# A change to a kernel

A Trainium2 kernel in Tile for eight cores. Each change is traced through the code before it is run; then its result is given, and at the end why.

## The inputs

From the reference program:

~~~python
D_MODEL = 1024
BATCH = 1
SEQ = 1024
DEPTH = 2
GRID_W = 64
CTX_LEN = 256
CHUNK = 128
WINDOW = 128
HEAD_DIM = 64
N_GROUPS = 4
GROUP_WIDTH = D_MODEL // N_GROUPS
MIX_WIDTH = N_GROUPS * GROUP_WIDTH
N_HEADS = GROUP_WIDTH // HEAD_DIM
N_KV_HEADS = N_HEADS // 2
KV_WIDTH = N_KV_HEADS * HEAD_DIM
IN_SPLITS = (2 * GROUP_WIDTH, GROUP_WIDTH,
             GROUP_WIDTH, GROUP_WIDTH, GROUP_WIDTH, GROUP_WIDTH,
             GROUP_WIDTH, KV_WIDTH, KV_WIDTH, GROUP_WIDTH,
             GROUP_WIDTH, KV_WIDTH, KV_WIDTH, GROUP_WIDTH)
IN_WIDTH = 11 * GROUP_WIDTH + 4 * KV_WIDTH
ROPE_BASE = 10000.0
RMS_EPS = 1e-6
ATTN_SCALE = HEAD_DIM ** -0.5
NEG_INF = -1e30
kernel_name = 'hybrid_parallel_group_flow_block'
_drawn_inputs = setup_float32
def setup_float32(seed: int = 0) -> dict:
    key = jax.random.key(0)
    ks = jax.random.split(key, 20)
    f32 = jnp.float32
    nrm = lambda k, shape, s: jax.random.normal(k, shape, f32) * s
    base_rate = jnp.asarray(np.log(-np.log(1.0 - 2.0 ** (-5.0 - np.arange(N_HEADS)))), f32)
    return {
        'x': nrm(ks[0], (BATCH, SEQ, D_MODEL), 1.0),
        'c': nrm(ks[1], (BATCH, D_MODEL), 1.0),
        'ctx': nrm(ks[2], (BATCH, CTX_LEN, D_MODEL), 1.0),
        'c_ctx': nrm(ks[3], (D_MODEL,), 1.0),
        'norm_gain': 1.0 + nrm(ks[4], (DEPTH, D_MODEL), 0.02),
        'w_mod': nrm(ks[5], (DEPTH, D_MODEL, 3 * D_MODEL), 0.5 * D_MODEL ** -0.5),
        'b_mod': nrm(ks[6], (DEPTH, 3 * D_MODEL), 0.01),
        'w_in': nrm(ks[7], (DEPTH, D_MODEL, IN_WIDTH), D_MODEL ** -0.5),
        'w_out': nrm(ks[8], (DEPTH, MIX_WIDTH, D_MODEL), MIX_WIDTH ** -0.5),
        'mlp_mix': nrm(ks[9], (DEPTH, N_HEADS, CHUNK, CHUNK), CHUNK ** -0.5),
        'mlp_bias': 1.0 + nrm(ks[10], (DEPTH, N_HEADS, CHUNK), 0.1),
        'ret_decay_fwd': base_rate + nrm(ks[11], (DEPTH, N_HEADS), 0.05),
        'ret_decay_bwd': base_rate + nrm(ks[12], (DEPTH, N_HEADS), 0.05),
        'ret_norm': 1.0 + nrm(ks[13], (DEPTH, N_HEADS, HEAD_DIM), 0.02),
        'attn_q_norm': 1.0 + nrm(ks[14], (DEPTH, HEAD_DIM), 0.02),
        'attn_k_norm': 1.0 + nrm(ks[15], (DEPTH, HEAD_DIM), 0.02),
        'swa_q_norm': 1.0 + nrm(ks[16], (DEPTH, HEAD_DIM), 0.02),
        'swa_k_norm': 1.0 + nrm(ks[17], (DEPTH, HEAD_DIM), 0.02),
        'swa_sink': nrm(ks[18], (DEPTH, N_HEADS), 0.5),
    }
def setup_float32(seed=0):
    import zlib
    import numpy as np
    out = dict(_drawn_inputs(seed))
    spreads = {}
    factors = {'norm_gain': 8.0,
     'b_mod': 5.959,
     'mlp_bias': 5.8,
     'ret_norm': 52.703,
     'attn_q_norm': 8.0,
     'attn_k_norm': 8.0,
     'swa_q_norm': 8.0,
     'swa_k_norm': 8.0,
     'swa_sink': 8.0}
    for name, (base, spread) in spreads.items():
        noise = np.random.default_rng([zlib.crc32(name.encode()), seed]).standard_normal(out[name].shape)
        drawn = base * np.exp(spread * noise) if base else spread * noise
        out[name] = jnp.asarray(drawn.astype(out[name].dtype))
    for name, factor in factors.items():
        out[name] = (out[name] * factor).astype(out[name].dtype)
    return out
def setup_inputs():
    return {k: jnp.asarray(v).astype(jnp.bfloat16) for k, v in setup_float32(0).items()}
~~~

## The kernel

This version passes the check below. Parts that the changes do not touch are left out, as marked.

~~~python
import numpy as np
import concourse.bass as bass
from concourse import mybir
from concourse.kernels.custom_comms.mesh import tile_mesh_allgather_device
F32 = mybir.dt.float32
BF = mybir.dt.bfloat16
I32 = mybir.dt.int32
HP = mybir.dt.float16
AF = mybir.ActivationFunctionType
OP = mybir.AluOpType
AX = mybir.AxisListType
ALL = ("core_a", "core_b", "hbm")
GROUPS = [list(range(8))]
ORDERED = {mybir.EngineType.PE, mybir.EngineType.DVE, mybir.EngineType.Activation, mybir.EngineType.Pool}
EPS = 1e-6
# ... lines 16 to 25 left out
def _tables():
# ... lines 27 to 31 left out
    for c in range(8):
# ... lines 33 to 35 left out
        pos = 128 * c + i
# ... lines 37 to 48 left out
        V = np.zeros((8, 2))
# ... lines 50 to 69 left out
        hp.append(np.concatenate([np.asarray(a, np.float64) for a in cols], 1))
        q = p[:, None]
        k = i[None, :]
        NEG = -1e30
        pn = np.where(k >= q, 0, NEG) if c > 0 else np.full((128, 128), NEG)
# ... lines 75 to 109 left out
        self.read = {}
# ... lines 111 to 114 left out
        self.last = None
# ... lines 116 to 131 left out
        self.last = eng
# ... lines 133 to 172 left out
    def tile(self, *a, **k):
        if self.est.active:
            if self.era != self.est.era:
                self.hist, self.era = [], self.est.era
            self.est.t0 = max(self.est.t0, self.ready(1))
        t_ = self.pool.tile(*a, **k)
        if self.est.active:
            self.hist.append(t_.tensor.name)
        return t_
def kernel(tc, ins, outs):
# ... lines 183 to 193 left out
    with es:
        P = lambda name, bufs=1, **k: es.enter_context(tc.tile_pool(name=name, bufs=bufs, **k))
        cst = P("cst")
        wcp = P("wcp", 13)
        wop = P("wop", 1)
        big = P("bigsb")
        wk = P("wk", 1)
        pbk = P("pbk", 3, space=bass.MemoryType.PSUM)
        ppj = P("ppj", 2, space=bass.MemoryType.PSUM)
        ppr = P("ppr", 2, space=bass.MemoryType.PSUM)
        pacc = P("pacc", 1, space=bass.MemoryType.PSUM)
        est = Estimate()
        V, S, G, T = (
# ... lines 207 to 209 left out
        pbk, ppj = Banks(pbk, 3, est), Banks(ppj, 2, est)
# ... lines 211 to 215 left out
        S.dma_start(out=cb[:], in_=d_cb[:, :])
        wmod = [cst.tile([128, 8, 384], BF, name=f"wmod{l}", tag="wmod") for l in range(2)]
        nc.sync.dma_start(out=wmod[0][:], in_=ins["w_mod"][0].rearrange("(k p) n -> p k n", p=128))
        xn = cst.tile([128, 1024], BF, name="xn")
        S.dma_start(out=xn[:], in_=ins["x"][0])
        cxn = cst.tile([32, 1024], BF, name="cxn")
        S.dma_start(out=cxn[:], in_=ins["ctx"][0])
        ch = cst.tile([128, 322], HP, name="ch")
        S.dma_start(out=ch[:], in_=d_ch[:, :])
# ... lines 225 to 234 left out
        wout = [None, None]
# ... lines 236 to 252 left out
        def load_wout(l, gate=None):
            wout[l] = wop.tile([128, 8, 1024], BF, name="wo")
# ... lines 255 to 262 left out
        S.dma_start(out=hpt[:], in_=d_hp[bass.ds(pid, 1), :, :].rearrange("o p n -> (o p) n"))
        decb = cst.tile([128, 2, 2, 4], BF, name="decb")
        G.dma_start(out=decb[:, 0], in_=ins["ret_decay_fwd"][:, :].partition_broadcast(128))
        G.dma_start(out=decb[:, 1], in_=ins["ret_decay_bwd"][:, :].partition_broadcast(128))
        sinkb = cst.tile([128, 2, 4], BF, name="sinkb")
        G.dma_start(out=sinkb[:], in_=ins["swa_sink"][:, :].partition_broadcast(128))
        mixn = [cst.tile([128, 4, 128], BF, name=f"mixn{l}") for l in range(2)]
        G.dma_start(out=mixn[0][:], in_=ins["mlp_mix"][0].rearrange("h i j -> i h j"))
        mixc = cst.tile([32, 4, 128], BF, name="mixc")
        off = (pid % 4) * 32
        G.dma_start(out=mixc[:], in_=ins["mlp_mix"][0][:, bass.ds(off, 32), :].rearrange("h i j -> i h j"))
# ... lines 274 to 283 left out
        G.dma_start(out=mkt[:], in_=d_mk[bass.ds(pid, 1), :, :].rearrange("o p n -> (o p) n"))
        G.dma_start(out=mixn[1][:], in_=ins["mlp_mix"][1].rearrange("h i j -> i h j"))
        idb, onerow, hsel, oneb = cb[:, 0:128], cb[:, 128:256], cb[:, 256:258], cb[:, 258:259]
        idh, roth, sel, delr = ch[:, 0:128], ch[:, 128:256], ch[:, 256:320], ch[:, 320:322]
# ... lines 288 to 294 left out
        ssq = cst.tile([128, 2], F32, name="ssq")
        V.memset(ssq[:], 1.0)
        ssh = cst.tile([128, 2], F32, name="ssh")
        kaug, vctx, qaug, qpad = {}, {}, {}, {}
        for ty, nk in (("g", 10), ("s", 5)):
# ... lines 300 to 306 left out
        def late_memsets(gate):
            def ms(ap, v):
# ... lines 309 to 319 left out
        C1 = 322
        mine1 = {ty: big.tile([128, C1], HP, name="mine1" + ty) for ty in ("g", "s")}
        for ty in ("g", "s"):
            G.memset(mine1[ty][:, 128:258], 2.0)
        nhalf = cst.tile([128, 1], F32, name="nhalf")
        G.memset(nhalf[:], -0.5)
        pows = []
        def rsqp(ps, n, scale, nm):
            x_ = wk.tile([128, n], F32, name="px" + nm)
            V.tensor_scalar(out=x_[:], in0=ps, scalar1=scale, scalar2=EPS, op0=OP.mult, op1=OP.add)
            h_ = wk.tile([128, n], HP, name="ph" + nm)
            pows.append(G.tensor_tensor(out=h_[:], in0=x_[:], in1=nhalf[:].to_broadcast([128, n]), op=OP.pow))
            return h_
        def rsqn(ps, n, scale, nm, fill=()):
# ... lines 334 to 353 left out
        psA = ppj.tile([128, 22], BF, name="pj")
        T.transpose(psA[:], rowsA[:], idb[0:22, 0:22])
        th0 = cst.tile([128, 16], F32, name="th0")
        S.activation(th0[:], psA[:, 0:16], AF.Tanh, scale=0.5)
        cond = cst.tile([128, 2, 8], HP, name="cond")
        V.scalar_tensor_tensor(
            out=cond[:].rearrange("p a b -> p (a b)"), in0=th0[:], scalar=1.0, in1=psA[:, 0:16], op0=OP.add, op1=OP.mult
        )
        bmodT = cst.tile([128, 6], F32, name="bmodT")
        V.tensor_copy(out=bmodT[:], in_=psA[:, 16:22])
        def mod_mv(l, dst):
            ps = ppj.tile([128, 6], F32, name="pj")
            for t in range(3):
                for kt in range(8):
                    T.matmul(
                        ps[:, 2 * t : 2 * t + 2], lhsT=wmod[l][:, kt, 128 * t : 128 * t + 128], rhs=cond[:, :, kt],
                        start=kt == 0, stop=kt == 7,
                    )
            return V.scalar_tensor_tensor(
                out=dst, in0=ps[:].rearrange("p (t c) -> p t c", c=2), scalar=0.5,
                in1=bmodT[:, 3 * l : 3 * l + 3].unsqueeze(2).to_broadcast([128, 3, 2]), op0=OP.mult, op1=OP.add,
            )
        mm0 = cst.tile([128, 3, 2], F32, name="mm0")
        gate0 = mod_mv(0, mm0[:])
        evmod = cst.tile([128, 8, 6], F32, name="evmod")
        tile_mesh_allgather_device(
            tc, evmod[:], mm0[:].rearrange("p a b -> p (a b)"), "R p f -> S p R f", replica_groups=GROUPS
# ... lines 381 to 389 stand in the diff
        V.tensor_copy(out=vB[:], in_=psB[:])
        qgain = cst.tile([128, 2, 2], F32, name="qgain")
        for ty in range(2):
            V.tensor_scalar(
                out=qgain[:, ty], in0=vB[:, 16 + 4 * ty : 18 + 4 * ty], scalar1=0.125 * 0.375, scalar2=None, op0=OP.mult
            )
        rgain = cst.tile([128, 4], F32, name="rgain")
        V.tensor_scalar(out=rgain[:], in0=vB[:, 24:28], scalar1=0.5 * 0.375, scalar2=None, op0=OP.mult)
        kgain = cst.tile([128, 2, 2], F32, name="kgain")
        for ty in range(2):
            V.tensor_scalar(
                out=kgain[:, ty], in0=vB[:, 18 + 4 * ty : 20 + 4 * ty], scalar1=0.375, scalar2=None, op0=OP.mult
# ... lines 402 to 409 left out
        def setup_common(gate):
            S.activation(lgrow[:], decb[:], AF.Exp)
            after(V.tensor_scalar(out=lgrow[:], in0=lgrow[:], scalar1=-1.0, scalar2=None, op0=OP.mult), gate)
            for hh in range(2):
                sl = slice(64 * hh, 64 * hh + 64)
# ... lines 415 to 462 left out
        def setup_mix(l):
            pm = ppj.tile([128, 4, 128], BF, name="pj")
            for h in range(4):
                T.transpose(pm[:, h], mixn[l][:, h], idb)
# ... lines 467 to 471 left out
        def setup_ctx():
            dct = wk.tile([128, 2, 4, 32], F32, name="dct")
            dc2 = wk.tile([128, 2, 4, 32], F32, name="dc2")
            for dd, pos, dst in ((1, cposb, dct), (0, cposf, dc2)):
                for cc in range(2):
                    G.tensor_tensor(
                        out=dst[:, cc], in0=pos[:, cc].unsqueeze(1).to_broadcast([128, 4, 32]),
                        in1=lgrow[:, dd, 0, :].unsqueeze(2).to_broadcast([128, 4, 32]), op=OP.mult,
                    )
            G.tensor_tensor(out=dct[:], in0=dct[:], in1=dc2[:], op=OP.add)
            dts["c"] = dct
        def finish_ctx():
            S.activation(Dc[:], dts["c"][:], AF.Exp)
            pm = ppj.tile([128, 4, 32], BF, name="pj")
            for h in range(4):
# ... lines 487 to 554 stand in the diff
                nv = 2 if width == 160 else 1
                pc = ppj.tile([128, n, nv, 2], F32, name="pj")
                for m in range(n):
                    for v in range(nv):
                        T.matmul(pc[:, m, v], lhsT=zs[:, m, 32 * v : 32 * v + 128], rhs=hsel, start=True, stop=True)
                r_ = rsqn(pc[:].rearrange("p a b c -> p (a b c)"), n * nv * 2, 1.0 / 64, nm)
                return r_[:].rearrange("p (a b c) -> p a b c", a=n, b=nv)
            def head_bc(r_, m0, n, width):
                pr = ppj.tile([128, n, width], F32, name="pj")
                for m in range(n):
                    for hh in range(2):
                        sl = slice(64 * hh, 64 * hh + 64)
                        T.matmul(
                            pr[sl, m, 0:128], lhsT=r_[:, m0 + m, 0, hh : hh + 1].to_broadcast([128, 64]), rhs=idh,
                            start=True, stop=True,
                        )
                        if width == 160:
                            T.matmul(
                                pr[sl, m, 128:160], lhsT=r_[:, m0 + m, 1, hh : hh + 1].to_broadcast([128, 64]),
                                rhs=idh[:, 96:128], start=True, stop=True,
                            )
                return pr
            def rope(zb, t1, n, width, nm):
                p3 = ppj.tile([128, n, width], F32, name="pj")
# ... lines 579 to 586 left out
            def sig(name, delay=0.0):
                sigs[name] = est.chain + delay
            def rel():
                slots.append(est.chain)
# ... lines 591 to 639 left out
                pc = ppj.tile([128, n, nv, 2], F32, name="pj")
# ... lines 641 to 648 left out
            def head_bc(r_, m0, n, width):
                pr = ppj.tile([128, n, width], F32, name="pj")
# ... lines 651 to 665 left out
                p3 = ppj.tile([128, 2, width], F32, name="pj")
# ... lines 667 to 681 left out
                psk = ppr.tile([128, 2, 160], F32, name="pr")
# ... lines 683 to 693 left out
                psv = ppr.tile([128, 320], F32, name="pr")
# ... lines 695 to 737 left out
                psq = ppr.tile([128, 2, NQ], F32, name="pr")
# ... lines 739 to 777 left out
            def ret_kv():
                yield from wait_w(1024)
                yield "slot"
                psr = ppr.tile([128, 2, 160], F32, name="pr")
# ... lines 782 to 789 left out
                psr = ppr.tile([128, 320], F32, name="pr")
# ... lines 791 to 804 left out
                pt = ppj.tile([128, 2, 128], HP, name="pj")
# ... lines 806 to 815 left out
                    psm = ppr.tile([128, 320], F32, name="pr")
# ... lines 817 to 821 left out
                pstt = ppj.tile([128, 2, 2, 128], F32, name="pj")
# ... lines 823 to 834 left out
                sig("ev2", 3.5 if last else 5.0)
                yield
                if not last:
                    load_wout(0, ex2)
                    wload(wmod[1][:], ins["w_mod"][1].rearrange("(k p) n -> p k n", p=128))
                    sig("wmod", 14.0)
                if last:
                    yield "slot"
                    psm = ppr.tile([128, 320], F32, name="pr")
# ... lines 844 to 846 left out
                    rel()
                sig("vN")
            if not last:
                evmod1 = cst.tile([128, 8, 6], F32, name="evmod1")
            def next_mod():
                yield "wmod"
                yield "cvd", 1
                mm1 = cst.tile([128, 3, 2], F32, name="mm1")
                mod_mv(1, mm1[:])
                yield
# ... lines 857 to 862 stand in the diff
                    yield f"w{a}"
            ctxc = wk.tile([128, 4, 256], HP, name="ctxc")
            def gather(ty):
                ci, kl = (0, 8) if ty == "g" else (1, 3)
                yield "ev" + ty
                for n, c0 in ((0, 258), (1, 290)):
                    V.tensor_copy(
                        out=ctxc[:, ci + 2 * n].rearrange("p (r i) -> p r i", r=8), in_=ev1[ty][:, :, c0 : c0 + 32]
                    )
                if ty == "g":
                    for g in range(2):
                        sl = slice(64 * g, 64 * g + 64)
                        G.tensor_copy(
                            out=kaug["g"][g][sl, 0:1024].rearrange("p (r i) -> p r i", r=8), in_=ev1["g"][sl, :, 0:128]
                        )
                else:
                    for n, dl in ((0, 7), (2, 1)):
                        slot = (pid + dl) % 8
                        for g in range(2):
                            sl = slice(64 * g, 64 * g + 64)
                            G.tensor_copy(
                                out=kaug["s"][g][sl, 128 * n : 128 * n + 128],
                                in_=ev1["s"][sl, bass.ds(slot, 1), 0:128].rearrange("p o i -> p (o i)"),
                            )
                        G.tensor_copy(
                            out=vswa[:, n // 2].rearrange("p g d -> p (g d)"),
                            in_=ev1["s"][:, bass.ds(slot, 1), 128:258].rearrange("p o i -> p (o i)"),
                        )
                for g in range(2):
                    sl = slice(64 * g, 64 * g + 64)
                    G.tensor_copy(out=kaug[ty][g][sl, kl * 128 : kl * 128 + 256], in_=ctxc[sl, ci])
                yield None, 1
                pv = ppj.tile([128, 2, 128], HP, name="pj")
                for cc in range(2):
                    T.transpose(pv[:, cc], ctxc[:, 2 + ci, 128 * cc : 128 * cc + 128], idh)
                S.activation(
                    vctx[ty][:, :, :, 0:64], pv[:].rearrange("p c (g d) -> p c g d", g=2), AF.Copy
# ... lines 900 to 904 left out
                    return ev1["g"][:, t, 128 + 65 * g : 193 + 65 * g] if t < 8 else vctx["g"][:, t - 8, g]
                if t >= 3:
                    return vctx["s"][:, t - 3, g]
                return mine1["s"][:, 128 + 65 * g : 193 + 65 * g] if t == 1 else vswa[:, t // 2, g]
# ... lines 909 to 916 stand in the diff
                yield "slot"
                ps = ppr.tile([128, 2, NQ], F32, name="pr")
                for a in range(2):
                    projT(ps[:, a], base + 128 * a, 0, NQ)
                    yield
                return ps
            def gate(nm, base):
                psg = yield from project(base)
                th = wk.tile([128, 2, NQ], F32, name="th" + nm, tag="th" if nm != "a" else "tha")
                S.activation(th[:], psg[:], AF.Tanh, scale=0.5)
                yield
                gt = wk.tile([128, 2, NQ], BF, name="gt" + nm)
                V.scalar_tensor_tensor(out=gt[:], in0=th[:], scalar=1.0, in1=psg[:], op0=OP.add, op1=OP.mult)
                gates[nm] = gt
                rel()
                sig("gate" + nm)
            def projections():
                psq = yield from project(768)
                S.activation(rqT[:], psq[:, :, 0:128], AF.Copy)
                if not last:
                    for hh in range(2):
                        sl = slice(64 * hh, 64 * hh + 64)
                        S.activation(rqpad[sl, :, hh, :], psq[sl, :, 128:160], AF.Copy)
                rel()
                sig("rq")
                psu = yield from project(0)
                yield from gelu2(ug[:], psu[:], [128, 2, NQ], "u")
                rel()
                yield from gate("a", 512)
                V.tensor_tensor(out=ug[:], in0=ug[:], in1=gates["a"][:], op=OP.mult)
                sig("ug")
            def gates_chain():
                for nm, base in (("r", 1536), ("g", 2304), ("s", 3072)):
                    yield from gate(nm, base)
            def own_mlp():
                yield "ug"
                yield "vN"
                yield "tables", 1
                psl = ppj.tile([128, 2, 2, 128], F32, name="pj")
                for a in range(2):
                    T.matmul(psl[:, a], lhsT=vN[:, 128 * a : 128 * a + 128], rhs=mixT[l][:, 2 * a : 2 * a + 2], start=True, stop=False)
                    T.matmul(psl[:, a], lhsT=onerow, rhs=biasr[l][:, 256 * a : 256 * a + 256], start=False, stop=True)
                for hh in range(2):
                    sl = slice(64 * hh, 64 * hh + 64)
                    V.scalar_tensor_tensor(
                        out=yT[sl, 0:2, 0:128], in0=psl[sl, :, hh], scalar=0.25, in1=ug[sl, :, 0:128], op0=OP.mult, op1=OP.mult
                    )
                sig("Ym")
                yield
            sks = {}
            accs = {}
            def maxima(ty):
# ... lines 969 to 983 left out
                            pbs = [pbk.tile([128, 512], F32, name="pb") for _ in range(2)]
# ... lines 985 to 993 left out
                        pbs = [pbk.tile([128, 512], F32, name="pb") for _ in range(2)]
# ... lines 995 to 1006 left out
                pbs = [pbk.tile([128, 2, 256], F32, name="pb") for _ in range(2)]
# ... lines 1008 to 1019 left out
                pn = ppj.tile([128, 4, 128], F32, name="pj")
# ... lines 1021 to 1031 left out
            def attend(ty):
# ... lines 1033 to 1043 left out
                pes = []
                for t in range(nk):
                    pb = pbk.tile([128, 512], F32, name="pb")
                    msk = ty == "s" and t in (0, 2)
                    for g in range(2):
                        T.matmul(
                            pb[:, 256 * g : 256 * g + 256], lhsT=kaug[ty][g][:, 128 * t : 128 * t + 128],
                            rhs=qaug[ty][g][:].rearrange("p r i -> p (r i)"), start=not msk or g == 0, stop=not msk,
                            skip_group_check=True,
                        )
                    if msk:
                        mo = 256 + 64 * t
                        T.matmul(
                            pb[:].rearrange("p (a i) -> p a i", a=4), lhsT=idb,
                            rhs=mkt[:, mo : mo + 128].unsqueeze(1).to_broadcast([128, 4, 128]), start=False, stop=True,
                            skip_group_check=True,
# ... lines 1060 to 1082 left out
                yi = 4 if ty == "g" else 6
                py = ppj.tile([128, 2, 128], BF, name="pj")
# ... lines 1085 to 1089 left out
            def ctx_attend(ty):
                yi = 4 if ty == "g" else 6
                kp = ctxc[:, 0 if ty == "g" else 1]
                qf = qpad[ty][:].rearrange("p g r i -> p (g r i)")
                pc = ppj.tile([128, 256], F32, name="pj")
# ... lines 1095 to 1106 left out
                ps2 = ppj.tile([128, 2, 128], F32, name="pj")
# ... lines 1108 to 1113 left out
                pacx = ppj.tile([128, 2, 65], F32, name="pj")
# ... lines 1115 to 1120 left out
                for g in range(2):
                    sl = slice(64 * g, 64 * g + 64)
                    if ty == "s":
                        V.scalar_tensor_tensor(
                            out=recc[sl], in0=skc[sl], scalar=2.0, in1=pacx[sl, g, 64:65], op0=OP.mult, op1=OP.add
# ... lines 1126 to 1130 left out
                V.tensor_tensor(out=rm[:], in0=delr, in1=recc[:].to_broadcast([128, 2]), op=OP.mult)
                yoc = wk.tile([128, 2, 64], HP, name="yoc" + ty)
                for g in range(2):
                    sl = slice(64 * g, 64 * g + 64)
                    V.tensor_tensor(
                        out=yoc[sl], in0=pacx[sl, g, 0:64].unsqueeze(1).to_broadcast([64, 2, 64]),
                        in1=rm[sl].unsqueeze(2).to_broadcast([64, 2, 64]), op=OP.mult,
                    )
                yield
                yield "gate" + ty, 1
# ... lines 1141 to 1147 stand in the diff
            scD = wk.tile([128, 4, 128], HP, name="scD")
            c2c = wk.tile([128, 6, 256], BF, name="c2c")
            def ret_scores():
                pscs = [pbk.tile([128, 2, 128], F32, name="pb") for _ in range(2)]
                for a in range(2):
                    for hh in range(2):
                        sl = slice(64 * hh, 64 * hh + 64)
                        T.matmul(pscs[hh][:, a], lhsT=rkT[sl, a, 0:128], rhs=rqT[sl, a], start=True, stop=True)
                for hh in range(2):
                    V.tensor_tensor(
                        out=scD[:].rearrange("p (a b) i -> p b a i", b=2)[:, hh], in0=pscs[hh][:],
                        in1=Dm[l][:].rearrange("p (a b) i -> p b a i", b=2)[:, hh], op=OP.mult,
                    )
                sig("scd")
                yield
            def retention():
                n2 = 4 if last else 6
# ... lines 1165 to 1169 left out
                for e_, r0, r1 in ((G, 0, 5), (V, 5, 8)):
                    e_.tensor_tensor(
# ... lines 1172 to 1179 left out
                    ptc = ppj.tile([128, 4, 128], BF, name="pj")
# ... lines 1181 to 1200 left out
                    pc = ppj.tile([128, 2, 4, 32], F32, name="pj")
# ... lines 1202 to 1211 left out
                pL = ppj.tile([128, 4, 64], F32, name="pj")
# ... lines 1213 to 1218 left out
                pS = ppj.tile([128, 2, 2, 128], F32, name="pj")
# ... lines 1220 to 1228 left out
                pry = ppj.tile([128, 2, 2, 128], F32, name="pj")
# ... lines 1230 to 1236 left out
                ry = wk.tile([128, 2, NQ], F32, name="ry")
                rs = wk.tile([128, 2, NQ], BF, name="rs")
                for hh in range(2):
                    sl = slice(64 * hh, 64 * hh + 64)
                    S.activation(ry[sl, :, 0:128], pry[sl, :, hh], AF.Copy)
                yield None, 1
                if not last:
                    prc = ppj.tile([128, 2, 2, 32], F32, name="pj")
# ... lines 1245 to 1247 left out
                    for hh in range(2):
                        sl = slice(64 * hh, 64 * hh + 64)
                        S.activation(ry[sl, :, 128:160], prc[sl, :, hh], AF.Copy)
                    yield None, 1
                V.tensor_tensor(out=rs[:], in0=ry[:], in1=ry[:], op=OP.mult)
                rr_ = head_rstd(rs, 2, NQ, "r")
                yield "gater"
                rg = wk.tile([128, 2, NQ], F32, name="rg")
                for a in range(2):
                    V.scalar_tensor_tensor(
                        out=rg[:, a], in0=ry[:, a], scalar=rgain[:, 2 * l + a : 2 * l + a + 1], in1=gates["r"][:, a],
                        op0=OP.mult, op1=OP.mult,
# ... lines 1260 to 1269 stand in the diff
                cv = []
                for cc in range(2):
                    pvc = ppj.tile([128, 2, 128], BF, name="pj")
                    for a in range(2):
                        T.transpose(pvc[:, a], c2c[:, 4 + a, 128 * cc : 128 * cc + 128], idb)
                    t_ = wk.tile([128, 2, 128], BF, name=f"cv{cc}")
                    S.activation(t_[:], pvc[:], AF.Copy)
                    cv.append(t_)
                    yield
                yield "ug", 1
                pml = ppj.tile([128, 2, 2, 32], F32, name="pj")
                for a in range(2):
                    for cc in range(2):
                        T.matmul(pml[:, a], lhsT=cv[cc][:, a], rhs=mixTc[:, cc, 2 * a : 2 * a + 2], start=cc == 0, stop=False)
                    T.matmul(pml[:, a], lhsT=onerow, rhs=biasc[:, 64 * a : 64 * a + 64], start=False, stop=True)
# ... lines 1285 to 1291 stand in the diff
            def gate_rows():
                for n in range(2):
                    pg = pbk.tile([128, 4, 128], F32, name="pb")
                    for ft in range(4):
                        T.matmul(
                            pg[:, ft], lhsT=gh[:, 4 * n + ft : 4 * n + ft + 1].to_broadcast([128, 128]), rhs=idh,
                            start=True, stop=True,
# ... lines 1299 to 1346 stand in the diff
                def part(n, ks):
                    for kt in ks:
                        T.matmul(
# ... lines 1350 to 1356 stand in the diff
                yield "Ys"
                for n in range(2):
                    part(n, (6, 7))
# ... lines 1360 to 1373 stand in the diff
                for g_ in gens:
                    yield from g_
            gh = wk.tile([128, 8], HP, name="gh")
            def early():
                est.active = False
                warm = pacc.tile([128, 4, 65], F32, name="acc")
                for _ in range(8):
                    nc.tensor.matmul(warm[:].rearrange("p a b -> p (a b)"), lhsT=idb, rhs=cb[:], start=True, stop=True)
                if not last:
                    late_memsets(rx_done)
                    setup_common(hT_done)
                    setup_kd(0)
                    setup_W(0)
                    setup_kd(1)
                    setup_W(1)
                    mask_W(0)
# ... lines 1390 to 1406 stand in the diff
                setup_mix(l)
                if not last:
                    yield None, 1
                    finish_ctx()
                sig("tables")
            def tables1():
                yield "tables"
                yield "redg"
                setup_dist(1)
            def qdecay():
                yield "rq"
                yield "tables"
                for d in range(2):
                    G.tensor_tensor(out=qfd[:, :, d], in0=rqT[:], in1=qd[l][:, :, d], op=OP.mult)
                sig("qfd", 1.4)
            est.reset()
            if not last:
                for a, t_ in zip(WIN_ORDER, (0, 0, 1.0, 3.0, 5.0, 7.0, 8.5, 10.0)):
                    sig(f"w{a}", t_)
            stages = [early(), keys(), query(0, "g"), query(1, "s"), gather("g"), gather("s")]
# ... lines 1427 to 1439 stand in the diff
            if not last:
# ... lines 1441 to 1447 stand in the diff
                evos = [big.tile([128, 8, 512], BF, name=f"evo{n}", tag="ev1g" if n == 0 else "ev2") for n in range(2)]
                with tc.collective(replica_groups=GROUPS, shared_outs=[e_[:] for e_ in evos], sems=2) as cc:
                    for n in range(2):
                        cc.remote_dma_broadcast_einops(evos[n][:], ons[n][:], remote_sem=cc.sems[n], repeat="R p f -> S p R f")
                    for n in range(2):
                        cc.wait_inc(cc.sems[n], 16, acquire=[evos[n][:]])
                for n in range(2):
                    cs = slice(512 * n, 512 * n + 512)
                    nc.sync.dma_start(out=out[0].rearrange("(r p) f -> p r f", p=128)[:, :, cs], in_=evos[n][:])
~~~

## The check

Each version is built for the chip and then run in the instruction-level simulator with its race detector on. The run must end, and the outputs must be finite and agree with the reference within bounds. A version can fail by a data race, a semaphore race, a deadlock, NaN or inf, wrong values, a read of memory that it has not written, or a refusal by the build. The simulator fills memory that was never written with NaN and refuses most reads of bytes that still belong to an earlier tile. Tile gives a tile its slot at its first write; tiles of one tag take their slots in the order in which the code first writes them, while other ready work may be reordered; a deadlock over slots is found when the kernel is built.

## Change 1, to the kernel above

~~~diff
--- before.py
+++ after.py
@@ -381,9 +381,9 @@
         )
         for n, a in enumerate(WIN_ORDER[1:8]):
             load_win(0, a, gate0 if n == 0 else None)
-        junk = wk.tile([128, 1024], BF, name="junk")
-        S.activation(junk[:], xn[:], AF.Square, accum_out=ssq[:, 0:1])
-        S.activation(junk[0:32, :], cxn[:], AF.Square, accum_out=ssq[0:32, 1:2])
+        junk = wk.tile([128, 1280], BF, name="junk")
+        S.activation(junk[:, 0:1024], xn[:], AF.Square, accum_out=ssq[:, 0:1])
+        S.activation(junk[0:32, 0:1024], cxn[:], AF.Square, accum_out=ssq[0:32, 1:2])
         psB = ppj.tile([128, 28], BF, name="pj")
         T.transpose(psB[:], rowsB[:], idb[0:28, 0:28])
         vB = cst.tile([128, 28], F32, name="vB")
@@ -487,68 +487,63 @@
                 T.transpose(pm[:, h], mixc[:, h], idb[0:32, 0:32])
             for cc in range(2):
                 V.tensor_scalar(out=mixTc[:, cc], in0=pm[:], scalar1=ind[:, cc : cc + 1], scalar2=None, op0=OP.mult)
-        xlat = xn
-        x1c = None
-        gateb = [big.tile([128, 1024], HP, name=f"gateb{l}", tag="gateb") for l in range(2)]
-        xcT = big.tile([128, 8, 32], BF, name="xcT")
+        gateb = {1: big.tile([128, 1024], HP, name="gateb")}
+        x1 = big.tile([128, 1024], HP, name="x1")
+        xT = big.tile([128, 8, 160], BF, name="xT")
+        x1T = big.tile([128, 8, 160], HP, name="x1T")
+        h1T = []
         for l in range(2):
             last = l == 1
             NQ = 128 if last else 160
             w = win[l]
             modv = evmod[:].rearrange("p r (t c) -> p (r t) c", c=2)
             if last:
-                V.tensor_tensor(out=ssq[:, 0:1], in0=ssh[:, 0:1], in1=ssh[:, 1:2], op=OP.add)
-                rx = rsqp(ssq[:, 0:1], 1, 1.0 / 1024, "x")
+                hT, KT = h1T[0], (0, 1, 2, 6, 7, 3, 4, 5)
             else:
                 rx = rsqp(ssq[:], 2, 1.0 / 1024, "x")
                 rx_done = pows[-1]
-            diag = wk.tile([128, 128], HP, name="diag")
-            V.tensor_tensor(out=diag[:], in0=idh, in1=rx[:, 0:1].to_broadcast([128, 128]), op=OP.mult)
-            pxs = [ppr.tile([128, 4, 128], F32, name="pr") for _ in range(2)]
-            px = lambda kt: pxs[kt // 4][:, kt % 4]
-            KT = (0, 4, 1, 5, 2, 6, 3, 7)
-            for kt in KT:
-                T.matmul(px(kt), lhsT=xlat[:, 128 * kt : 128 * kt + 128], rhs=diag[:], start=True, stop=True)
-            if not last:
+                diag = wk.tile([128, 128], HP, name="diag")
+                V.tensor_tensor(out=diag[:], in0=idh, in1=rx[:, 0:1].to_broadcast([128, 128]), op=OP.mult)
+                pxs = [ppr.tile([128, 4, 128], F32, name="pr") for _ in range(2)]
+                px = lambda kt: pxs[kt // 4][:, kt % 4]
+                KT = (4, 5, 6, 7, 0, 1, 2, 3)
+                for kt in KT:
+                    T.matmul(px(kt), lhsT=xn[:, 128 * kt : 128 * kt + 128], rhs=diag[:], start=True, stop=True)
                 pxc = ppj.tile([128, 8, 32], F32, name="pj")
-                xrc = wk.tile([128, 8, 32], F32, name="xrc")
+                xrc = wk.tile([128, 8, 32], HP, name="xrc")
                 diagc = wk.tile([32, 32], HP, name="diagc")
                 V.tensor_tensor(out=diagc[:], in0=idh[0:32, 0:32], in1=rx[0:32, 1:2].to_broadcast([32, 32]), op=OP.mult)
                 for kt in range(8):
                     T.matmul(pxc[:, kt], lhsT=cxn[:, 128 * kt : 128 * kt + 128], rhs=diagc[:], start=True, stop=True)
-                xsrc = pxc
-            else:
-                xsrc = xrc
-            Am = cst.tile([128, 8, 2], F32, name=f"Am{l}")
-            V.scalar_tensor_tensor(
-                out=Am[:], in0=modv[:, 8:16], scalar=1.0,
-                in1=vB[:, 8 * l : 8 * l + 8].unsqueeze(2).to_broadcast([128, 8, 2]), op0=OP.add, op1=OP.mult,
-            )
-            hT = wk.tile([128, 8, 160], HP, name="hT")
-            for kt in KT:
-                if kt >= 4:
-                    S.activation(
-                        hT[:, kt, 0:128], px(kt), AF.Identity, scale=Am[:, kt, 0:1], bias=modv[:, kt, 0:1]
-                    )
-                else:
-                    V.tensor_scalar(
-                        out=hT[:, kt, 0:128], in0=px(kt), scalar1=Am[:, kt, 0:1], scalar2=modv[:, kt, 0:1],
-                        op0=OP.mult, op1=OP.add,
-                    )
-            V.tensor_tensor(
-                out=xrc[:], in0=xsrc[:], in1=Am[:, :, 1].unsqueeze(2).to_broadcast([128, 8, 32]), op=OP.mult
-            )
-            hT_done = V.tensor_tensor(
-                out=hT[:, :, 128:160], in0=xrc[:], in1=modv[:, 0:8, 1].unsqueeze(2).to_broadcast([128, 8, 32]), op=OP.add
-            )
+                Am = cst.tile([128, 8, 2], F32, name=f"Am{l}")
+                V.scalar_tensor_tensor(
+                    out=Am[:], in0=modv[:, 8:16], scalar=1.0,
+                    in1=vB[:, 8 * l : 8 * l + 8].unsqueeze(2).to_broadcast([128, 8, 2]), op0=OP.add, op1=OP.mult,
+                )
+                hT = wk.tile([128, 8, 160], HP, name="hT")
+                xrl = wk.tile([128, 4, 128], HP, name="xrl")
+                for kt in range(4, 8):
+                    S.activation(hT[:, kt, 0:128], px(kt), AF.Identity, scale=Am[:, kt, 0:1], bias=modv[:, kt, 0:1])
+                V.tensor_tensor(
+                    out=xrc[:], in0=pxc[:], in1=Am[:, :, 1].unsqueeze(2).to_broadcast([128, 8, 32]), op=OP.mult
+                )
+                V.tensor_tensor(
+                    out=xrl[:], in0=pxs[0][:], in1=Am[:, 0:4, 0].unsqueeze(2).to_broadcast([128, 4, 128]), op=OP.mult
+                )
+                V.tensor_tensor(
+                    out=hT[:, :, 128:160], in0=xrc[:], in1=modv[:, 0:8, 1].unsqueeze(2).to_broadcast([128, 8, 32]), op=OP.add
+                )
+                hT_done = V.tensor_tensor(
+                    out=hT[:, 0:4, 0:128], in0=xrl[:], in1=modv[:, 0:4, 0].unsqueeze(2).to_broadcast([128, 4, 128]), op=OP.add
+                )
             def projT(dst, a, n0=0, n1=160):
                 b = max(o for o in WIN_ORDER if o <= a)
                 for kt in KT:
-                    T.matmul(dst, lhsT=w[b][:, kt, a - b : a - b + 128], rhs=hT[:, kt, n0:n1], start=kt == 0, stop=kt == 7)
+                    T.matmul(dst, lhsT=w[b][:, kt, a - b : a - b + 128], rhs=hT[:, kt, n0:n1], start=kt == KT[0], stop=kt == KT[-1])
             def projN(dst, a, n):
                 b = max(o for o in WIN_ORDER if o <= a)
                 for kt in KT:
-                    T.matmul(dst, lhsT=hT[:, kt, 0:128], rhs=w[b][:, kt, a - b : a - b + n], start=kt == 0, stop=kt == 7)
+                    T.matmul(dst, lhsT=hT[:, kt, 0:128], rhs=w[b][:, kt, a - b : a - b + n], start=kt == KT[0], stop=kt == KT[-1])
             C2 = 384 if last else 448
             mine2 = big.tile([128, C2], BF, name=f"mine2_{l}", tag="mine2")
             def head_rstd(zs, n, width, nm):
@@ -857,6 +852,7 @@
                 tile_mesh_allgather_device(
                     tc, evmod1[:], mm1[:].rearrange("p a b -> p (a b)"), "R p f -> S p R f", replica_groups=GROUPS, stream="c"
                 )
+                sig("mod1", 4.0)
                 yield
             def wait_w(a):
                 if not last:
@@ -909,8 +905,7 @@
             gates = {}
             rqT = wk.tile([128, 2, 128], HP, name="rqT")
             ug = wk.tile([128, 2, NQ], BF, name="ug")
-            yT = wk.tile([128, 8, 128], BF, name="yT")
-            yTc = wk.tile([128, 8, 32], BF, name="yTc")
+            yT = wk.tile([128, 8, NQ], BF, name="yT")
             qfd = wk.tile([128, 2, 2, 128], BF, name="qfd")
             def project(base):
                 yield from wait_w(base)
@@ -1141,7 +1136,7 @@
                 pyc = ppj.tile([128, 2, 32], F32, name="pj")
                 T.matmul(pyc[:], lhsT=yoc[:].rearrange("p r d -> p (r d)"), rhs=sel, start=True, stop=True)
                 V.tensor_tensor(
-                    out=yTc[:, yi : yi + 2], in0=pyc[:], in1=gates[ty][:, :, 128:160], op=OP.mult
+                    out=yT[:, yi : yi + 2, 128:160], in0=pyc[:], in1=gates[ty][:, :, 128:160], op=OP.mult
                 )
                 sig("C" + ty)
                 yield
@@ -1260,10 +1255,10 @@
                     )
                 yield None, 1
                 prr = head_bc(rr_, 0, 2, NQ)
-                V.tensor_tensor(out=yT[:, 2:4], in0=rg[:, :, 0:128], in1=prr[:, :, 0:128], op=OP.mult)
+                V.tensor_tensor(out=yT[:, 2:4, 0:128], in0=rg[:, :, 0:128], in1=prr[:, :, 0:128], op=OP.mult)
                 sig("Yr")
                 if not last:
-                    V.tensor_tensor(out=yTc[:, 2:4], in0=rg[:, :, 128:160], in1=prr[:, :, 128:160], op=OP.mult)
+                    V.tensor_tensor(out=yT[:, 2:4, 128:160], in0=rg[:, :, 128:160], in1=prr[:, :, 128:160], op=OP.mult)
                     sig("Cr")
                 yield
             def ctx_mlp():
@@ -1285,7 +1280,7 @@
                 for hh in range(2):
                     sl = slice(64 * hh, 64 * hh + 64)
                     V.scalar_tensor_tensor(
-                        out=yTc[sl, 0:2], in0=pml[sl, :, hh], scalar=0.25, in1=ug[sl, :, 128:160], op0=OP.mult, op1=OP.mult
+                        out=yT[sl, 0:2, 128:160], in0=pml[sl, :, hh], scalar=0.25, in1=ug[sl, :, 128:160], op0=OP.mult, op1=OP.mult
                     )
                 yield
                 sig("Cm")
@@ -1299,48 +1294,12 @@
                         )
                     S.activation(gateb[l][:, 512 * n : 512 * n + 512].rearrange("p (a b) -> p a b", a=4), pg[:], AF.Copy)
                 yield
-            def ctx_out():
-                for n_ in ("Cg", "Cs", "Cr", "Cm", "slot"):
+            if last:
+                tx = wk.tile([128, 1280], HP, name="tx", tag="junk")
+                ons = [big.tile([128, 512], BF, name=f"on{n}") for n in range(2)]
+            def residual():
+                for n_ in ("x1", "pes", "slot"):
                     yield n_
-                poc = ppr.tile([128, 8, 32], F32, name="pr")
-                for ft in range(8):
-                    for kt in range(8):
-                        T.matmul(
-                            poc[:, ft], lhsT=wout[l][:, kt, 128 * ft : 128 * ft + 128], rhs=yTc[:, kt],
-                            start=kt == 0, stop=kt == 7,
-                        )
-                    if ft % 2:
-                        yield "lead"
-                sig("ctxout")
-                V.tensor_tensor(
-                    out=x1c[:], in0=poc[:], in1=modv[:, 16:24, 1].unsqueeze(2).to_broadcast([128, 8, 32]), op=OP.mult
-                )
-                rel()
-                V.tensor_tensor(out=x1c[:], in0=x1c[:], in1=xcT[:], op=OP.add)
-                sqc = wk.tile([128, 8, 32], BF, name="sqc")
-                S.activation(sqc[:], x1c[:], AF.Square)
-                yield None, 1
-                pcs = ppj.tile([32, 1], F32, name="pj")
-                for kt in range(8):
-                    T.matmul(pcs[:], lhsT=sqc[:, kt], rhs=oneb, start=kt == 0, stop=kt == 7)
-                V.tensor_copy(out=ssq[0:32, 1:2], in_=pcs[:])
-                rxc = rsqp(ssq[:, 1:2], 1, 1.0 / 1024, "xc")
-                sig("rxc", 0.9)
-                yield "rxc", 1
-                pxc = ppj.tile([128, 32], F32, name="pj")
-                T.matmul(pxc[:], lhsT=rxc[0:32, 0:1].to_broadcast([32, 128]), rhs=idh[0:32, 0:32], start=True, stop=True)
-                V.tensor_tensor(out=xrc[:], in0=x1c[:], in1=pxc[:].unsqueeze(1).to_broadcast([128, 8, 32]), op=OP.mult)
-                yield
-            tx = wk.tile([128, 1024], HP, name="tx")
-            if last:
-                ons = [big.tile([128, 512], BF, name=f"on{n}") for n in range(2)]
-            else:
-                x1 = big.tile([128, 1024], HP, name="x1")
-            def residual():
-                for n_ in ("Ym", "Yr", "Yg", "pes", "slot"):
-                    yield n_
-                if not last:
-                    yield "ctxout"
                 pos = [ppr.tile([128, 512], F32, name="pr")]
                 yield "slot"
                 pos.append(ppr.tile([128, 512], F32, name="pr"))
@@ -1350,7 +1309,8 @@
                             pos[n][:], lhsT=yT[:, kt], rhs=wout[l][:, kt, 512 * n : 512 * n + 512],
                             start=kt == 0, stop=kt == 7, skip_group_check=True,
                         )
-                for ks in ((0, 1, 2), (3, 4, 5)):
+                for need, ks in (("Ym", (0, 1)), ("Yg", (4, 5)), ("Yr", (2, 3))):
+                    yield need
                     for n in range(2):
                         part(n, ks)
                         yield "lead"
@@ -1360,14 +1320,74 @@
                     cs = slice(512 * n, 512 * n + 512)
                     V.tensor_tensor(out=tx[:, cs], in0=pos[n][:], in1=gateb[l][:, cs], op=OP.mult)
                     rel()
-                    if last:
-                        V.tensor_tensor(out=ons[n][:], in0=tx[:, cs], in1=xlat[:, cs], op=OP.add)
-                    else:
-                        V.tensor_tensor(out=x1[:, cs], in0=tx[:, cs], in1=xlat[:, cs], op=OP.add)
-                        S.activation(junk[:, cs], x1[:, cs], AF.Square, accum_out=ssh[:, n : n + 1])
-                yield
-            if not last:
-                x1c = big.tile([128, 8, 32], F32, name="x1c")
+                    V.tensor_tensor(out=ons[n][:], in0=tx[:, cs], in1=x1[:, cs], op=OP.add)
+                yield
+            def next_input():
+                for n_ in ("scd", "attg", "mod1", "pes", "Ym", "Cm"):
+                    yield n_
+                G160 = big.tile([128, 8, C1], HP, name="G160", tag="ev1g")[:, :, 0:160]
+                AS = big.tile([128, 8, C1], HP, name="AS160", tag="ev1s")
+                A160, S160 = AS[:, :, 0:160], AS[:, :, 160:320]
+                hT = wk.tile([128, 8, 160], HP, name="hT")
+                h1T.append(hT)
+                for c, c0, c1 in ((0, 0, 128), (1, 128, 160)):
+                    G.tensor_copy(
+                        out=G160[:, :, c0:c1], in_=modv[:, 16:24, c].unsqueeze(2).to_broadcast([128, 8, c1 - c0])
+                    )
+                mod1 = evmod1[:].rearrange("p r (t c) -> p (r t) c", c=2)
+                pos = [pbk.tile([128, 3, 160], F32, name="pb") for _ in range(3)]
+                A1 = cst.tile([128, 8, 2], F32, name="A1")
+                G.tensor_scalar(out=A1[:], in0=mod1[:, 8:16], scalar1=1.0, scalar2=None, op0=OP.add)
+                G.tensor_tensor(out=A1[:], in0=A1[:], in1=vB[:, 8:16].unsqueeze(2).to_broadcast([128, 8, 2]), op=OP.mult)
+                for dst, src in ((A160, A1), (S160, mod1)):
+                    for c, c0, c1 in ((0, 0, 128), (1, 128, 160)):
+                        G.tensor_copy(out=dst[:, :, c0:c1], in_=src[:, 0:8, c].unsqueeze(2).to_broadcast([128, 8, c1 - c0]))
+                fts = ((0, 1, 2), (3, 4, 5), (6, 7))
+                def part(b, ks):
+                    for n, ft in enumerate(fts[b]):
+                        for kt in ks:
+                            T.matmul(
+                                pos[b][:, n], lhsT=wout[l][:, kt, 128 * ft : 128 * ft + 128], rhs=yT[:, kt],
+                                start=kt == 0 and n == 0, stop=kt == 7, skip_group_check=True,
+                            )
+                for need, ks in (("m", (0, 1)), ("g", (4, 5)), ("r", (2, 3))):
+                    yield "Y" + need
+                    yield "C" + need
+                    for b in range(3):
+                        part(b, ks)
+                        yield "lead"
+                yield "Ys"
+                yield "Cs", 1
+                for b in range(3):
+                    part(b, (6, 7))
+                sq = wk.tile([128, 1280], BF, name="sq", tag="junk")[:].rearrange("p (a b) -> p a b", a=8)
+                fs = [slice(f[0], f[-1] + 1) for f in fts]
+                for b, f in enumerate(fs):
+                    V.tensor_tensor(out=x1T[:, f], in0=pos[b][:, 0 : f.stop - f.start], in1=G160[:, f], op=OP.mult)
+                    (G, G, V)[b].tensor_tensor(out=x1T[:, f], in0=x1T[:, f], in1=xT[:, f], op=OP.add)
+                    S.activation(sq[:, f], x1T[:, f], AF.Square)
+                pn = ppj.tile([128, 160], F32, name="pj")
+                for kt in range(8):
+                    T.matmul(pn[:], lhsT=oneb.to_broadcast([128, 128]), rhs=sq[:, kt], start=kt == 0, stop=kt == 7)
+                ms = wk.tile([128, 160], F32, name="ms")
+                rB = wk.tile([128, 160], HP, name="rB")
+                V.tensor_tensor(out=hT[:, 0:6], in0=x1T[:, 0:6], in1=A160[:, 0:6], op=OP.mult)
+                V.tensor_scalar(out=ms[:], in0=pn[:], scalar1=1.0 / 1024, scalar2=EPS, op0=OP.mult, op1=OP.add)
+                V.tensor_tensor(out=hT[:, 6:8], in0=x1T[:, 6:8], in1=A160[:, 6:8], op=OP.mult)
+                G.tensor_tensor(out=rB[:], in0=ms[:], in1=nhalf[:].to_broadcast([128, 160]), op=OP.pow)
+                for b, f in enumerate(fs):
+                    e_, n = (V, V, G)[b], f.stop - f.start
+                    e_.tensor_tensor(out=hT[:, f], in0=hT[:, f], in1=rB[:].unsqueeze(1).to_broadcast([128, n, 160]), op=OP.mult)
+                    e_.tensor_tensor(out=hT[:, f], in0=hT[:, f], in1=S160[:, f], op=OP.add)
+                yield
+            def natural():
+                yield "redg", 1
+                pt = ppj.tile([128, 8, 128], HP, name="pj")
+                for kt in range(8):
+                    T.transpose(pt[:, kt], x1T[:, kt, 0:128], idh)
+                S.activation(x1[:].rearrange("p (a b) -> p a b", a=8), pt[:], AF.Copy)
+                sig("x1")
+                yield
             def when(need, *gens):
                 for n_ in need:
                     yield n_
@@ -1390,17 +1410,23 @@
                     mask_W(1)
                     setup_dist(0)
                     setup_ctx()
-                V.tensor_copy(out=gh[:], in_=modv[:, 16:24, 0])
+                if last:
+                    V.tensor_copy(out=gh[:], in_=modv[:, 16:24, 0])
                 setup_qd(l)
                 sig("kd")
                 yield
             def tables():
                 yield "evg", 1
                 if not last:
+                    pxt = ppj.tile([128, 8, 128], BF, name="pj")
+                    for kt in range(8):
+                        T.transpose(pxt[:, kt], xn[:, 128 * kt : 128 * kt + 128], idb)
+                    S.activation(xT[:, :, 0:128], pxt[:], AF.Copy)
+                    yield None, 1
                     pxt = ppj.tile([128, 8, 32], BF, name="pj")
                     for kt in range(8):
                         T.transpose(pxt[:, kt], cxn[:, 128 * kt : 128 * kt + 128], idb[0:32, 0:32])
-                    S.activation(xcT[:], pxt[:], AF.Copy)
+                    S.activation(xT[:, :, 128:160], pxt[:], AF.Copy)
                     yield
                 finish_ret(l)
                 yield None, 1
@@ -1427,13 +1453,14 @@
             stages += [when(("ev2", "tables"), retention()), ret_kv(), maxima("g"), maxima("s")]
             stages += [tables()]
             if not last:
-                stages += [ctx_out()]
                 stages += [when(("ev2", "tables"), ctx_mlp())]
                 stages += [when(("gatg", "qg"), ctx_attend("g")), when(("gats", "qs"), ctx_attend("s"))]
-            stages += [attend("g"), when(("attg",), attend("s")), residual()]
+            stages += [attend("g"), when(("attg",), attend("s")), residual() if last else next_input()]
             stages += [when(("rq", "tables"), ret_scores()), qdecay()]
-            stages += [own_mlp(), projections(), gates_chain(), when(("evg",), gate_rows())]
-            if not last:
+            stages += [own_mlp(), projections(), gates_chain()]
+            if last:
+                stages += [natural(), when(("evg",), gate_rows())]
+            else:
                 stages += [next_mod(), tables1()]
             with tc.manual_schedule(engines=ORDERED):
                 drive(*stages)
@@ -1441,7 +1468,6 @@
                 for a in WIN_ORDER:
                     load_win(1, a)
             if not last:
-                xlat = x1
                 evmod = evmod1
                 load_wout(1)
             else:
~~~

### Trace

1. The hunks, in order.
- `junk` grows to 1280 BF columns; both Square writes take 0:1024.
- Layer-input hunk: `gateb` for layer 1 only; `x1` now allocated here; new `xT`, `x1T`; layer 0 gets new `KT`, HP `xrc` and `xrl`; layer 1 takes `hT` from `h1T[0]`; `projT`/`projN` flags follow `KT`.
- `next_mod` signals `mod1`.
- `yT` becomes [128,8,NQ] and absorbs `yTc`; four writers change.
- `ctx_out` goes; `residual` serves layer 1 only, with `tx` on tag `junk`.
- New `next_input` (tags `ev1g`, `ev1s`, `hT`, `junk`, three `pb` banks, one `pj`) and `natural` (one `pj`).
- `early` writes `gh` only when last; `tables` adds transposes of `xn`; stages change; `xlat = x1` goes.

2. Layer 0 input. `px(kt)` puts kt 0..3 in `pxs[0]` and 4..7 in `pxs[1]`. ScalarE handles 4..7 one by one. VectorE takes `pxs[0][:]` times `Am[:, 0:4, 0]` into `xrl`, then adds `modv[:, 0:4, 0]` into `hT[:, 0:4, 0:128]`. Context: `pxc` times `Am[:, :, 1]` into `xrc`, plus shift, into 128:160. All eight kt and all 160 columns are written. Each VectorE op has at most one PSUM input.

3. `projT` flags. Layer 0 `KT` starts with 4 and ends with 3, so `start=kt == KT[0]` fires on the first issued matmul and `stop` on kt 3. Layer 1 order (0,1,2,6,7,3,4,5) names each index once; start on 0, stop on 5. A leftover `kt == 0` would have cleared bits mid-group; both functions were altered.

4. Names. `next_input` assigns its own `hT`, `pos` and `part`, so the closure `hT` of `projT` stays layer 0's until the next loop pass, when `hT, KT = h1T[0], ...` runs. `h1T.append(hT)` runs inside layer 0's `drive`, before that. `rx_done` and `hT_done` are used only under `if not last`. `gateb[l]` is met with l = 1 only, as `gate_rows` is staged under `last`.

5. PSUM groups in `next_input`. A bank is [128,3,160] F32 = 1920 of 2048 bytes. For b=0, ks=(0,1): n=0 kt=0 has start and clears the bank's bits; kt=1 adds; n=1 kt=0 has no start, but columns 160..319 have clear bits, so it overwrites; n=2 likewise. Could three groups open at once clobber each other? By the Trainium skill's PSUM page, start only on the first matmul of a bank, with disjoint columns, is one of the working idioms. The middle trips (4,5), (2,3) add; (6,7) ends with stop. Bank 2 has two groups; `f.stop - f.start` = 2 keeps the read inside them.

6. `pbk` slots. Three `pb` tiles need all three slots. Printed earlier users are attention, `ret_scores` and `maxima`; `next_input` waits for `scd`, `attg` and `pes`. `gate_rows`, the other user, is not staged in layer 0. Where `pes` is raised is left out, though the removed residual used the same name.

7. Tags `ev1g`/`ev1s`. In the printed lines `ev1["g"]` is read by `gather("g")` and, as values, in attention g; the wait is `attg`. `ev1["s"]` is read only in `gather("s")` in the printed lines; attention s uses the copies `kaug`, `vswa`, `vctx`. Both G160 and AS have the gather's shape [128,8,322] HP. Could peers broadcast layer 1 data over G160? A tile of the same tag must have its slot before its first write, and layer 1's keys need `hT`, computed from G160 and S160. The allocation lines of `ev1` are left out; nothing printed shows a tile held over both layers.

8. Tag `hT`. The new tile's first write is `hT[:, 0:6] = x1T * A160`, after `Ys` and `Cs`. Layer 0 readers of the old tile are keys, queries, retention, projections and gates; their results feed Ym, Yg, Yr, Ys or the context parts, all awaited. The old readers are therefore issued earlier and the slot can be freed.

9. Tag `junk`. The order is `junk` (BF, 2560 bytes), `sq` (BF, 2560), `tx` (HP, 2560). `sq` is last read by the eight `pn` matmuls of layer 0; `tx` is written in layer 1. Only 0:1024 of `tx` is used, each half written before it is read.

10. Operands. In `next_input` GpSimd touches `modv`, `evmod1`, `A1`, `vB`, `x1T`, `xT`, `ms`, `nhalf`, `rB`, `hT`, `G160` and `AS`, all SBUF. VectorE reads `pos[b]` and `pn`, one PSUM input each. `oneb.to_broadcast([128,128])` as `lhsT` sums `sq` over partitions into every row, 160 columns. Inputs start at partition 0, so no quadrant differs.

11. Arithmetic. x1T = gate * (y W_out) + x, with column 0 of the modulation for own tokens and column 1 for context. Then hT = x1T * (1+scale) * gain * rstd + shift, with `vB[:, 8:16]` as layer 1's gain. `ms` divides by 1024 and adds EPS; power -0.5 follows. Does x1T * A160 overflow fp16 before rstd? Gains near 8 times x1 in the hundreds give thousands, against 65504; this is an estimate, not a bound.

12. Sources. `xT[:, :, 0:128]` and 128:160 are written in `tables` before its signal; retention waits for `tables`, and `next_input` waits for `Yr` before reading xT. `A1` reads `evmod1` after `mod1`, raised after the gather is issued; Tile orders the data. `natural` reads all of `x1T[:, kt, 0:128]` into one 2048-byte bank, and `residual` waits for `x1`.

13. Removed waits: `ctxout` and `rxc` were raised and awaited only inside removed code. `slot` pairs: `ctx_out` took one and released one; `next_input` takes none. `next_mod` waits for `wmod` and `cvd`; no printed line of `next_input` raises either, so no cycle shows.

14. `yT` at 160 columns. `own_mlp` already writes `0:128`; retention was changed to `0:128`; context writers use 128:160. Attention's own write lies in left-out lines; a bare `yT[:, yi : yi + 2]` there would mismatch 128 against 160. That cannot be decided from the printed lines. All eight kt then have 160 columns before their matmuls, by the Y and C waits.

15. Space: xT and x1T add, while `xcT`, `x1c`, `sqc` and the separate `tx` leave; the net is about 3 KB per partition, and the total cannot be formed.

16. Weighing. No printed line leads to a fault. The riskiest access is the write of G160 over the gather buffer; `yield n_` over "attg" and the tag's release order close it as far as the printed lines show. The residue is attention's unseen `yT` slice, the `ev1` allocation and the space total. The forecast is a pass.

Verdict before the run: it passes the check (chance of passing: 74 in 100).

### Result

The version passed the check.

## Why change 1 passed

A near version read memory that it had not written, or went out of bounds:

~~~text
concourse.bass_interp.WorkerFailure: Worker process crashed during simulation: 1 (exit code 1), 2 (exit code 1), 3 (exit code 1), 4 (exit code 1), 5 (exit code 1), 6 (exit code 1), 7 (exit code 1), 8 (exit code 1)
Worker 1 raised RuntimeError: Attempt to read data for sbuf tensor evmod1_330 (id: 87) accessed memory that's uninitialized
(The other workers' errors are in this exception's `raised`, and on stderr.)
~~~

From that version to this one:

~~~diff
--- before.py
+++ after.py
@@ -853,4 +853,5 @@
                     tc, evmod1[:], mm1[:].rearrange("p a b -> p (a b)"), "R p f -> S p R f", replica_groups=GROUPS, stream="c"
                 )
+                sig("mod1", 4.0)
                 yield
             def wait_w(a):
@@ -1323,5 +1324,5 @@
                 yield
             def next_input():
-                for n_ in ("scd", "attg", "pes", "Ym", "Cm"):
+                for n_ in ("scd", "attg", "mod1", "pes", "Ym", "Cm"):
                     yield n_
                 G160 = big.tile([128, 8, C1], HP, name="G160", tag="ev1g")[:, :, 0:160]
~~~

The change moves layer 1's modulation into layer 0's pass: `next_input` reads `evmod1` through `mod1 = evmod1[:].rearrange(...)` to form `A1` and `S160`. `evmod1` is filled only by the `tile_mesh_allgather_device` call which the separate generator `next_mod` issues. Tile draws dependencies from accesses as they are traced, so a reader traced before that gather has no writer to wait for.

The line that keeps the order is `sig("mod1", 4.0)` directly after the gather call, with `"mod1"` in the wait list of `next_input`. The reader's code then runs only once the gather has been traced, and Tile makes the reads wait for its data.

The near version differs in just these two lines. Its message names the tensor for worker 1: "sbuf tensor evmod1_330 ... accessed memory that's uninitialized". All eight workers crashed; the errors of the other seven are not printed. The likely reader is the `G.tensor_scalar` for `A1`, the first `evmod1` read in `next_input`; the message does not name the instruction. The deciding rule, that dependencies follow traced order, comes from the language's description; the message agrees with it.

On a chip. No chip run of this version is shown, and a pass in the simulator leaves that open.

The trace in hindsight. The forecast was right. Step 12 decided it: "`A1` reads `evmod1` after `mod1`, raised after the gather is issued; Tile orders the data"; this is exactly the near version's fault. Step 16 ranked the write of G160 as "the riskiest access"; the near version's run shows the unordered read of `evmod1` breaking instead.

Step 15's net of about 3 KB holds, though its list is short. `xT` and `x1T` add 5120 bytes, `xrl` 1024, `ms` and `rB` 960, and the wider `junk` 512; `tx`, `x1c`, `xcT`, `sqc` and the halved `xrc` give back 4608.

The pass settles the doubts over attention's unseen `yT` slice, the `ev1` allocation and the space total. Steps 6, 7, 13 and 14 leaned on left-out lines and said so. Step 7's answer about peers orders only this core's own work: a peer's keys wait for the peer's own `hT`, so what holds back its broadcast is not in the printed lines.

To carry over. When a read moves into another generator of a hand-driven schedule, check that its wait list names a signal raised after the call that writes the buffer, since a reader traced first gets no dependency on that writer.
